# A change to a kernel

A Trainium2 kernel in Tile. Each change is traced through the code before it is run; then its result is given, and at the end why.

## The inputs

From the reference program:

~~~python
D_MODEL = 2048
BATCH = 1
SEQ = 256
DEPTH = 1
D_MIX = D_MODEL
GM_GROUPS = 8
GM_DIM = 128
GM_WIDTH = GM_GROUPS * GM_DIM
CHUNK = 128
NA_HEADS = 16
HEAD_DIM = 64
NA_WIDTH = NA_HEADS * HEAD_DIM
IN_WIDTH = 2 * GM_WIDTH + 3 * NA_WIDTH
GRID_W = 64
NA_ROWS = 8
NA_COLS = 16
N_KEYS = 128
N_EXPERTS = N_KEYS * N_KEYS
PEER_HEADS = 8
PEER_QDIM = 256
PEER_QHALF = PEER_QDIM // 2
PEER_TOPK = 16
PEER_CHUNK = 128
ALPHA = (2.0 * DEPTH) ** 0.25
BETA = (8.0 * DEPTH) ** -0.25
LN_EPS = 1e-5
kernel_name = "hymba_gmlp_natten_peer_deepnorm"
_first_inputs = setup_inputs
_narrow_inputs = setup_inputs
~~~

The reference program's inputs, by name, type and shape:

~~~text
x: float32 [1, 256, 2048]
w_in: float32 [1, 2048, 5120]
b_in: float32 [1, 5120]
v_norm_g: float32 [1, 1024]
v_norm_b: float32 [1, 1024]
w_spatial: float32 [1, 8, 128, 128]
b_spatial: float32 [1, 8, 128]
rpb: float32 [1, 16, 15, 31]
w_out: float32 [1, 2048, 2048]
b_out: float32 [1, 2048]
ln1_g: float32 [1, 2048]
ln1_b: float32 [1, 2048]
peer_wq: float32 [1, 2048, 2048]
peer_subkeys: float32 [1, 8, 2, 128, 128]
peer_u: float32 [1, 16384, 2048]
peer_v: float32 [1, 16384, 2048]
ln2_g: float32 [1, 2048]
ln2_b: float32 [1, 2048]
~~~

## The kernel

This version passes the check below.

~~~python
from contextlib import ExitStack
import numpy as np
import concourse.bass as bass
import concourse.tile as tile
from concourse import mybir
from concourse._compat import with_exitstack
F32 = mybir.dt.float32
F32R = mybir.dt.float32r
I32 = mybir.dt.int32
BF16 = mybir.dt.bfloat16
U32 = mybir.dt.uint32
AF = mybir.ActivationFunctionType
OP = mybir.AluOpType
AX = mybir.AxisListType
P = 128
T = 256
D = 2048
KD = D // P
GRP = 8
NH = 16
HD = 64
PH = 8
TK = 16
NKEY = 128
ALPHA = 2.0 ** 0.25
EPS = 1e-5
LOW = -3.0e38
RAW_BUFS = 5
LOOK = 3
MORE = 4
DENSE = 3
CAP = (49, 28, 28)
FIRST = (0, CAP[0], CAP[0] + CAP[1])
NB = sum(CAP)
VBUFS = 5
NONE = 128.0 * 200
LAST = 3
HEAD = 3
KEPT1 = 2
EARLY = 0
VEC_PER_UNIT = 0.64
class Unit:
    __slots__ = ("mm", "pre", "post", "early", "dest", "src")
    def __init__(self, mm, pre=None, post=None, early=None, dest=None):
        self.mm, self.pre, self.post, self.early, self.dest = mm, pre, post, early, dest
@with_exitstack
def tile_encoder_block(ctx: ExitStack, tc: tile.TileContext, a, out):
    nc = tc.nc
    vec, act, pool, pe = nc.vector, nc.scalar, nc.gpsimd, nc.tensor
    const = ctx.enter_context(tc.tile_pool(name="const", bufs=1))
    xsp = ctx.enter_context(tc.tile_pool(name="xsp", bufs=1))
    rawp = ctx.enter_context(tc.tile_pool(name="rawp", bufs=RAW_BUFS))
    hlp = ctx.enter_context(tc.tile_pool(name="hlp", bufs=LOOK + 1))
    dram = ctx.enter_context(tc.tile_pool(name="dram", bufs=1, space=bass.MemoryType.DRAM))
    psp = ctx.enter_context(tc.tile_pool(name="psp", bufs=1, space=bass.MemoryType.PSUM))
    ctx.enter_context(tc.manual_schedule())
    def bank(i):
        return psp.tile([P, 512], F32, name=f"bank{i}", tag=f"bank{i}")
    def const_tile(shape, name, dt=F32):
        return const.tile(shape, dt, name=name, tag=name)
    def load_const(name, shape, src):
        t = const_tile(shape, name)
        pool.dma_start(t, src)
        return t
    def row_bcast(ap1d, n):
        return bass.AP(tensor=ap1d.tensor, offset=ap1d.offset, ap=[[0, P], [1, n]])
    loads, units = [], []
    fin = {"rest": [], "rest1": []}
    def add_stream(src, us):
        assert len(us) == 2 * src.shape[0]
        for i, u in enumerate(us):
            u.src = (0, len(loads) + i // 2, i % 2)
        for r in range(src.shape[0]):
            loads.append(src[r])
        units.extend(us)
    state = dict(split=0, mm=0, load=0, out=0)
    raws, HL = {}, {}
    vraws = {}
    lanes = {}
    posts = []
    def emit_load():
        r = state["load"]
        if r >= len(loads):
            return
        raws[r] = [rawp.tile([P, 1024], F32, name="raw", tag="raw"), 2]
        if r >= 2:
            nc.sync.dma_start(raws[r][0], loads[r])
        elif r == 1:
            for q, h in ((0, 0), (1, 0), (1, 1), (0, 1)):
                nc.sync.dma_start(raws[q][0][:, h * 512:(h + 1) * 512], loads[q][:, h * 512:(h + 1) * 512])
        state["load"] += 1
    def emit_split():
        n = state["split"]
        if n >= len(units):
            return
        if units[n].early:
            units[n].early()
        kind, r, h = units[n].src
        src = vraws if kind else raws
        raw = src[r][0][:, h * 512:(h + 1) * 512]
        if units[n].dest:
            H, L = units[n].dest()
        else:
            p = hlp
            if more:
                p = more["p"] if more["n"] > LOOK else hlp
                more["n"] = (more["n"] + 1) % (LOOK + 1 + MORE)
            H = p.tile([P, 512], F32R, name="H", tag="H")
            L = p.tile([P, 512], F32R, name="L", tag="L")
        if len(H.shape) == 3:
            raw = raw.rearrange("p (k t) -> p k t", t=T)
        act.activation(H, raw, AF.Copy)
        vec.tensor_tensor(L, raw, H.bitcast(F32), op=OP.subtract)
        HL[n] = (H, L)
        state["split"] += 1
        src[r][1] -= 1
        if src[r][1] == 0:
            del src[r]
            if kind:
                emit_values()
            else:
                emit_load()
    more = {}
    credit = {"v": 0.0}
    def step_lanes():
        credit["v"] = min(credit["v"] + VEC_PER_UNIT, VEC_PER_UNIT)
        for key in list(lanes):
            if key[:2] == "to" and credit["v"] <= -0.6:
                continue
            q = lanes[key]
            while q:
                try:
                    credit["v"] -= next(q[0]) or 0.0
                    break
                except StopIteration:
                    q.pop(0)
            if not q:
                del lanes[key]
    def add_bg(key, gen):
        lanes.setdefault(key, []).append(gen)
    def drain_lanes():
        while lanes:
            step_lanes()
    def flush_posts():
        now = posts[:]
        del posts[:]
        for f in now:
            f()
    def run_units(upto):
        while state["mm"] < upto:
            n = state["mm"]
            ahead = 0
            while state["split"] < len(units):
                u = units[state["split"]]
                if state["split"] > n and ahead == 2 or not u.dest and state["out"] > LOOK + (MORE if more else 0):
                    break
                state["out"] += not u.dest
                ahead += 1
                emit_split()
            u = units[n]
            if u.pre:
                u.pre()
            H, L = HL.pop(n)
            state["out"] -= not u.dest
            if u.mm:
                u.mm(H, L)
            flush_posts()
            if u.post:
                posts.append(u.post)
            state["mm"] += 1
            step_lanes()
    xs = {}
    def new_x():
        xs["X"] = xsp.tile([P, KD, 2, T], F32R, name="xHL", tag="xHL")
        xs["H"], xs["L"] = xs["X"][:, :, 0, :], xs["X"][:, :, 1, :]
    new_x()
    def stationary_units(bank_of, finish):
        st = {}
        us = []
        for j in range(4):
            def pre(j=j):
                if j == 0:
                    st["ps"] = bank_of()
            def mm(H, L, j=j):
                ps = st["ps"]
                for i in range(4):
                    k = 4 * j + i
                    h, l = H[:, i * P:(i + 1) * P], L[:, i * P:(i + 1) * P]
                    pe.matmul(ps, lhsT=h, rhs=xs["X"][:, k].rearrange("p j t -> p (j t)"),
                              start=k == 0, stop=False)
                    pe.matmul(ps[:, T:], lhsT=l, rhs=xs["H"][:, k, :], start=False, stop=k == KD - 1)
            us.append(Unit(mm, pre=pre, post=(lambda: finish(st.pop("ps"))) if j == 3 else None))
        return us
    def moving_unit(sH, sL, dst, first, last, tbs=(0, 1)):
        def mm(H, L):
            for tb in tbs:
                h, l, ps = sH(tb), sL(tb), dst(tb)
                pe.matmul(ps, lhsT=h, rhs=H, start=first, stop=False)
                pe.matmul(ps, lhsT=l, rhs=H, start=False, stop=False)
                pe.matmul(ps, lhsT=h, rhs=L, start=False, stop=last)
        return mm
    pre_stack = ExitStack()
    prem = pre_stack.enter_context(tc.tile_pool(name="prem", bufs=1))
    mixH = prem.tile([P, KD, T], F32R, name="mixH")
    mixL = prem.tile([P, KD, T], F32R, name="mixL")
    res = prem.tile([P, 2, D], F32, name="res")
    q_stack = ExitStack()
    preq = q_stack.enter_context(tc.tile_pool(name="preq", bufs=1))
    qT = preq.tile([P, GRP, T], F32, name="qT")
    kT = preq.tile([P, GRP, T], F32, name="kT")
    val = preq.tile([P, 2, 1024], F32, name="val")
    vg = preq.tile([P, 2, 1024], F32, name="vg")
    uT = preq.tile([P, GRP, T], F32, name="uT")
    wsT = preq.tile([P, GRP, P], F32, name="wsT")
    bsb = preq.tile([P, GRP, P], F32, name="bsb")
    vng = preq.tile([P, 1024], F32, name="vng")
    vnb = preq.tile([P, 1024], F32, name="vnb")
    rr = {"n": 0}
    free_banks = [0, 1, 2, 7]
    def next_bank():
        i = free_banks[rr["n"] % 4]
        rr["n"] += 1
        return bank(i)
    def halves(ps, then):
        t = const.tile([P, T], F32, name="half", tag="w", bufs=3)
        act.activation(t, ps[:, T:], AF.Copy)
        then(ps[:, :T], t)
    def q_finish(b):
        def f(ps):
            def add(p, t):
                vec.scalar_tensor_tensor(t, p, binT[:, b:b + 1], t, op0=OP.add, op1=OP.add)
                vec.tensor_scalar(qT[:, b, :], t, HD ** -0.5, None, op0=OP.mult)
            halves(ps, add)
        return f
    def k_finish(b):
        def f(ps):
            halves(ps, lambda p, t: vec.scalar_tensor_tensor(kT[:, b, :], p, binT[:, 8 + b:9 + b], t,
                                                             op0=OP.add, op1=OP.add))
            if b == 0:
                add_bg("att1", pause(4))
            for h in range(2):
                add_bg("att%d" % h, attention(h, 2 * b + h))
        return f
    def u_finish(b):
        def f(ps):
            halves(ps, lambda p, t: vec.tensor_tensor(uT[:, b, :], p, t, op=OP.add))
            posts.append(lambda: act.activation(uT[:, b, :], uT[:, b, :], AF.Gelu, bias=binT[:, 16 + b:17 + b],
                                                scale=1.0))
        return f
    def moving_units(cg, dest, after):
        st = {}
        us = []
        def fin():
            for tb in range(2):
                vec.tensor_tensor(dest(tb), st[tb], st["b"], op=OP.add)
            if after:
                after()
        for k in range(KD):
            def pre(k=k):
                if k == 0:
                    st[0], st[1] = next_bank(), next_bank()
                    st["b"] = preq.tile([P, 512], F32, name="brow", tag="brow", bufs=1)
                    nc.sync.dma_start(st["b"], row_bcast(a["b_row"][cg], 512))
            us.append(Unit(
                moving_unit(lambda tb, k=k: xs["H"][:, k, tb * P:(tb + 1) * P],
                            lambda tb, k=k: xs["L"][:, k, tb * P:(tb + 1) * P],
                            lambda tb: st[tb], k == 0, k == KD - 1),
                pre=pre, post=fin if k == KD - 1 else None))
        return us
    def ln_scale(st, n):
        mv = const.tile([P, 2], F32, name="mv", tag="mv", bufs=2)
        vec.bn_aggr(mv, st[:, :n, :])
        sd = const.tile([P, 1], F32, name="sd", tag="sd", bufs=2)
        act.activation(sd, mv[:, 1:2], AF.Sqrt, bias=epst, scale=1.0)
        rs = const.tile([P, 1], F32, name="rs", tag="rs", bufs=2)
        vec.reciprocal(rs, sd)
        return mv, rs
    att_stack = ExitStack()
    attp = att_stack.enter_context(tc.tile_pool(name="attp", bufs=2))
    biases = {}
    def load_bias(h):
        if h < NH and h not in biases:
            t = attp.tile([P, 2, T], F32, name="abias", tag="abias", bufs=3)
            nc.sync.dma_start(t, a["bias"][h])
            biases[h] = t
    def attention(lane, h):
        j, o = h // 2, HD * (h % 2)
        sb, tb_ = (3, 4) if lane == 0 else (5, 6)
        load_bias(h)
        bt = biases[h]
        sc = bank(sb)
        for qb in range(2):
            pe.matmul(sc[:, qb * T:(qb + 1) * T], lhsT=qT[o:o + HD, j, qb * P:(qb + 1) * P],
                      rhs=kT[o:o + HD, j, :], start=True, stop=True)
        yield
        s2 = attp.tile([P, 2, T], F32, name="s2", tag="s2")
        mx = attp.tile([P, 2], F32, name="mx", tag="mx")
        sm = attp.tile([P, 2], F32, name="sm", tag="sm")
        for qb in range(2):
            vec.tensor_tensor_reduce(out=s2[:, qb, :], in0=sc[:, qb * T:(qb + 1) * T], in1=bt[:, qb, :],
                                     scale=1.0, scalar=LOW, op0=OP.add, op1=OP.max, accum_out=mx[:, qb:qb + 1])
        nm = attp.tile([P, 2], F32, name="nm", tag="nm")
        vec.tensor_scalar(nm, mx, -1.0, None, op0=OP.mult)
        load_bias(h + 2)
        yield
        for qb in range(2):
            act.activation(s2[:, qb, :], s2[:, qb, :], AF.Exp, bias=nm[:, qb:qb + 1], scale=1.0,
                           accum_out=sm[:, qb:qb + 1])
        yield
        rc = attp.tile([P, 2], F32, name="rc", tag="rc")
        vec.reciprocal(rc, sm)
        for qb in range(2):
            vec.tensor_scalar(s2[:, qb, :], s2[:, qb, :], rc[:, qb:qb + 1], None, op0=OP.mult)
        yield
        tp = bank(tb_)
        for qb in range(2):
            for kb in range(2):
                pe.transpose(tp[:, kb * T + qb * P:kb * T + (qb + 1) * P], s2[:, qb, kb * P:(kb + 1) * P], ident)
        yield
        pT = attp.tile([P, 2, T], F32, name="pT", tag="pT")
        act.activation(pT.rearrange("p k q -> p (k q)"), tp, AF.Copy)
        yield
        pv = bank(tb_)
        for kb in range(2):
            pe.matmul(pv[o:o + HD, :T], lhsT=val[:, kb, h * HD:(h + 1) * HD], rhs=pT[:, kb, :],
                      start=kb == 0, stop=kb == 1)
        yield
        act.activation(mixH[o:o + HD, GRP + j, :], pv[o:o + HD, :T], AF.Copy)
        yield
        vec.tensor_tensor(mixL[o:o + HD, GRP + j, :], pv[o:o + HD, :T],
                          mixH[o:o + HD, GRP + j, :].bitcast(F32), op=OP.subtract)
    def pause(n):
        for _ in range(n):
            yield
    def v_norm():
        for tb in range(2):
            act.activation(vg[:, tb, :], vg[:, tb, :], AF.Gelu)
        yield
        yield
        mr = []
        for tb in range(2):
            st = const.tile([P, 2, 6], F32, name="bst", tag="bst", bufs=2)
            for c in range(2):
                vec.bn_stats(st[:, c, :], vg[:, tb, c * 512:(c + 1) * 512])
                yield
            mr.append(ln_scale(st, 2))
        for tb in range(2):
            mv, rs = mr[tb]
            for c in range(2):
                s = slice(c * 512, (c + 1) * 512)
                vec.scalar_tensor_tensor(vg[:, tb, s], vg[:, tb, s], mv[:, 0:1], vng[:, s],
                                         op0=OP.subtract, op1=OP.mult)
                yield
                vec.scalar_tensor_tensor(vg[:, tb, s], vg[:, tb, s], rs, vnb[:, s], op0=OP.mult, op1=OP.add)
                yield
        yield from pause(12)
        for g in range(GRP):
            yield from spatial(g)
    def spatial(g):
        ps = bank(5 + g % 2)
        for n in range(2):
            pe.matmul(ps[:, n * P:(n + 1) * P], lhsT=vg[:, n, g * P:(g + 1) * P], rhs=wsT[:, g, :],
                      start=True, stop=True)
        yield
        sv = attp.tile([P, 2, P], F32, name="sv", tag="sv")
        vec.tensor_tensor(sv, ps[:, :T].rearrange("p (n q) -> p n q", n=2),
                          bsb[:, None, g, :].to_broadcast([P, 2, P]), op=OP.add)
        mx = attp.tile([P, T], F32, name="mixraw", tag="mixraw")
        vec.tensor_tensor(mx, sv.rearrange("p n q -> p (n q)"), uT[:, g, :], op=OP.mult)
        yield
        act.activation(mixH[:, g, :], mx, AF.Copy)
        yield
        vec.tensor_tensor(mixL[:, g, :], mx, mixH[:, g, :].bitcast(F32), op=OP.subtract)
        yield
    mixps = {}
    def wout_units(dcs, held=0):
        us = []
        for k in range(KD):
            keep = k >= KD - held
            for dc in dcs:
                def pre(k=k, dc=dc):
                    if k == 0:
                        for tb in range(2):
                            mixps[tb, dc] = bank((0, 1, 2, 7, 3, 4, 5, 6)[dc * 2 + tb])
                def mm(H, L, k=k, dc=dc, keep=keep):
                    def part(tbs):
                        moving_unit(lambda tb: mixH[:, k, tb * P:(tb + 1) * P],
                                    lambda tb: mixL[:, k, tb * P:(tb + 1) * P],
                                    lambda tb: mixps[tb, dc], k == 0, k == KD - 1, tbs)(H, L)
                    if keep:
                        part((0,))
                        fin["rest1"].append(lambda: part((1,)))
                    else:
                        part((0, 1))
                us.append(Unit(
                    mm, pre=pre,
                    dest=(lambda k=k: [lnp.tile([P, 512], F32R, name="%s%d" % (q, k)) for q in ("wH", "wL")]) if keep else None,
                    post=(lambda dc=dc: add_bg("mix", mix_done(dc))) if k == KD - 1 and not held else None))
        return us
    def mix_done(dc, tbs=(0, 1)):
        for tb in tbs:
            s = res[:, tb, dc * 512:(dc + 1) * 512]
            vec.tensor_tensor(s, mixps[tb, dc], s, op=OP.add)
            yield
            vec.bn_stats(x1st[tb][:, dc, :], s)
            yield
    x1st = {}
    scores = {}
    top = {}
    got = {}
    seen = {}
    def wq_finish(b):
        def f(ps):
            qs = topp.tile([P, T], F32, name="qs", tag="qs", bufs=2)
            halves(ps, lambda p, t: vec.tensor_tensor(qs, p, t, op=OP.add))
            def later():
                yield
                sp = bank(6)
                for tb in range(2):
                    pe.matmul(sp[:, tb * P:(tb + 1) * P], lhsT=qs[:, tb * P:(tb + 1) * P], rhs=subT[:, b, :],
                              start=True, stop=True)
                yield
                act.activation(scores["s"][:, :, b, :], sp[:, :T].rearrange("p (t n) -> p t n", t=2), AF.Copy)
                if b % 2 == 1:
                    for tb in range(2):
                        add_bg("topk", topk(tb, b // 2))
                yield
            add_bg("score", later())
        return f
    def count_seen(tb, h, c, A, B):
        yield from pause(5)
        for k in range(PH):
            pe.matmul(seen[tb][:, :NKEY], lhsT=A[:, k, :], rhs=B[:, k, :], start=h == 0 and c == 0 and k == 0,
                      stop=h == PH - 1 and c == 1 and k == PH - 1)
        got["seen"] = got.get("seen", 0) + 1
        yield
    def topk(tb, h):
        def tile_(shape, name, dt=F32):
            return topp.tile(shape, dt, name=name, tag="%s%d" % (name, tb), bufs=1)
        tv, ti, tif = tile_([P, 2, TK], "tv"), tile_([P, 2, TK], "ti", U32), tile_([P, 2, TK], "tif")
        for p in range(2):
            s = scores["s"][:, tb, 2 * h + p, :]
            s2 = tile_([P, NKEY], "s2k")
            vec.max(tv[:, p, 0:8], s)
            vec.max_index(ti[:, p, 0:8], tv[:, p, 0:8], s)
            vec.match_replace(out=s2, in_to_replace=tv[:, p, 0:8], in_values=s, imm_value=LOW)
            yield 0.7
            vec.max(tv[:, p, 8:16], s2)
            vec.max_index(ti[:, p, 8:16], tv[:, p, 8:16], s2)
            yield 0.5
        vec.tensor_copy(tif, ti)
        cand, cand2 = tile_([P, TK, TK], "cand"), tile_([P, TK * TK], "cand2")
        vec.tensor_tensor(cand, tv[:, 0, :, None].to_broadcast([P, TK, TK]),
                          tv[:, 1, None, :].to_broadcast([P, TK, TK]), op=OP.add)
        yield 0.45
        cf = cand.rearrange("p a b -> p (a b)")
        best = top["best"][:, tb, h, :]
        pos = tile_([P, TK], "pos", U32)
        vec.max(best[:, 0:8], cf)
        vec.max_index(pos[:, 0:8], best[:, 0:8], cf)
        yield 0.7
        vec.match_replace(out=cand2, in_to_replace=best[:, 0:8], in_values=cf, imm_value=LOW)
        vec.max(best[:, 8:16], cand2)
        yield 0.7
        vec.max_index(pos[:, 8:16], best[:, 8:16], cand2)
        pp = tile_([P, 2, TK], "pp", U32)
        vec.tensor_scalar(pp[:, 0, :], pos, 4, None, op0=OP.logical_shift_right)
        vec.tensor_scalar(pp[:, 1, :], pos, 15, None, op0=OP.bitwise_and)
        pf = tile_([P, 2, TK], "pf")
        vec.tensor_copy(pf, pp)
        yield 0.65
        for p in range(2):
            oh = cand if p == 0 else cand2.rearrange("p (a b) -> p a b", b=TK)
            vec.tensor_tensor(oh, pf[:, p, :, None].to_broadcast([P, TK, TK]),
                              iota[:, None, 0:TK].to_broadcast([P, TK, TK]), op=OP.is_equal)
            vec.tensor_tensor(oh, oh, tif[:, p, None, :].to_broadcast([P, TK, TK]), op=OP.mult)
            yield 0.7
            vec.tensor_reduce(top["i%d" % p][:, tb, h, :], oh, axis=AX.X, op=OP.add)
            yield 0.35
        if tb not in seen:
            seen[tb] = bank((2, 7)[tb])
        for c in range(2):
            s = slice(c * PH, (c + 1) * PH)
            A, B = [topp.tile([P, PH, NKEY], BF16, name="hot%d" % p, tag="hot%d" % p, bufs=4) for p in range(2)]
            for p, o in enumerate((A, B)):
                vec.tensor_tensor(o, iota[:, None, :].to_broadcast([P, PH, NKEY]),
                                  top["i%d" % p][:, tb, h, s, None].to_broadcast([P, PH, NKEY]), op=OP.is_equal)
                yield 1.1
            add_bg("seen", count_seen(tb, h, c, A, B))
            yield
        got[h] = got.get(h, 0) + 1
        if got[h] == 2:
            add_bg("gate", gate_head(h))
    tab = [dram.tile([NKEY * P + 1, 2 * P], F32, name="tab%d" % tb) for tb in range(2)]
    gate, put, hput = {}, {}, {0: [], 1: []}
    def after(i, js):
        for j in js:
            tc.add_manual_dep(i, j.name, mybir.DependencyInfo(mybir.DependencyClass.Sync, mybir.DependencyReason.DATA),
                              reason="the table's order")
    def apart(tb, i):
        tc.declare_no_dep(i, group="tab%d" % tb, reason="places that differ")
        tc.add_to_no_dep_group("tab%d" % tb, i)
        return i
    def zero_table():
        z = preq.tile([P, T], F32, name="zero", tag="zero")
        pool.memset(z, 0.0)
        for tb in range(2):
            nc.sync.dma_start(tab[tb][0:1, :], z[0:1, :])
        for c in range(16):
            for tb in range(2):
                yield from pause(4)
                nc.sync.dma_start(tab[tb][1 + c * 1024:1 + (c + 1) * 1024, 0:P].rearrange("(p r) t -> p r t", r=8),
                                  z[:, None, 0:P].to_broadcast([P, 8, P]))
    def gate_head(h):
        b = top["best"][:, :, h, :]
        e = topp.tile([P, 2, TK], F32, name="ge", tag="ge", bufs=2)
        vec.tensor_tensor(e, b, b[:, :, 0:1].to_broadcast([P, 2, TK]), op=OP.subtract)
        act.activation(e, e, AF.Exp)
        pl = topp.tile([P, 2, TK], F32, name="pl", tag="pl", bufs=2)
        for tb in range(2):
            vec.tensor_scalar(pl[:, tb], top["i0"][:, tb, h, :], float(2 * P), tcol, op0=OP.mult, op1=OP.add)
        vec.scalar_tensor_tensor(gate["i"][:, :, h, :], top["i1"][:, :, h, :], float(2 * P * P), pl, op0=OP.mult, op1=OP.add)
        yield
        sm = topp.tile([P, 2], F32, name="gs", tag="gs", bufs=2)
        vec.tensor_reduce(sm, e, axis=AX.X, op=OP.add)
        vec.reciprocal(sm, sm)
        vec.tensor_tensor(gate["g"][:, :, h, :], e, sm[:, :, None].to_broadcast([P, 2, TK]), op=OP.mult)
        yield
        now = {0: [], 1: []}
        for k in range(TK):
            for tb in range(2):
                i = apart(tb, pool.indirect_dma_start(
                    out=tab[tb].rearrange("e (t o) -> (e t) o", o=1),
                    out_offset=bass.IndirectOffsetOnAxis(ap=gate["i"][:, tb, h, k:k + 1], axis=0),
                    in_=gate["g"][:, tb, h, k:k + 1], in_offset=None, compute_op=OP.add).ins)
                now[tb].append(i)
        for tb in range(2):
            after(now[tb][0], put.get(tb, []))
            put[tb] = now[tb]
        top["done"] = top.get("done", 0) + 1
    def u_finish_block(b):
        def f(ps):
            held = {}
            def add(p, t):
                vec.tensor_tensor(t, p, t, op=OP.add)
                held["t"] = t
            halves(ps, add)
            def gelu():
                s = upp.tile([P, T], F32, name="hs", tag="hs", bufs=3)
                act.activation(s, held["t"], AF.Gelu)
                for tb in range(2):
                    hput[tb].append(apart(tb, nc.scalar.dma_start(tab[tb][1 + b * P:1 + (b + 1) * P, P:],
                                                                  s[:, tb * P:(tb + 1) * P]).ins))
                if b == NKEY - 1:
                    more_tabs()
            posts.append(gelu)
        return f
    lists = {}
    def make_lists():
        f = lp.tile([P, 2, NKEY], F32, name="f")
        for tb in range(2):
            vec.tensor_scalar(f[:, tb, :], seen[tb][:, :NKEY], 0.0, None, op0=OP.is_gt)
        vec.memset(f[:, :, :DENSE], 0.0)
        cls = lp.tile([P, 3, NKEY], BF16, name="cls")
        vec.tensor_tensor(cls[:, 0, :], f[:, 0, :], f[:, 1, :], op=OP.mult)
        for j in range(2):
            vec.tensor_tensor(cls[:, 1 + j, :], f[:, j, :], cls[:, 0, :], op=OP.subtract)
        yield 1.4
        yield
        sums = bank(2)
        for k in range(3):
            pe.matmul(sums[:, k * P:(k + 1) * P], lhsT=cls[:, k, :], rhs=ones, start=True, stop=True)
        yield
        tot = lp.tile([P, 3, P], BF16, name="tot")
        act.activation(tot.rearrange("p k b -> p (k b)"), sums[:, :3 * P], AF.Copy)
        yield
        yield
        place, count = bank(3), bank(7)
        for k in range(3):
            s = slice(k * P, (k + 1) * P)
            pe.matmul(place[:, s], lhsT=less, rhs=cls[:, k, :], start=True, stop=False)
            pe.matmul(place[:, s], lhsT=tot[:, k, :], rhs=less, start=False, stop=True)
        for k in range(3):
            pe.matmul(count[:, 16 * k:16 * k + 16], lhsT=tot[:, k, :], rhs=ones[:, :16], start=True, stop=True)
        yield
        w = [lp.tile([P, NKEY], F32, name="w%d" % k) for k in range(3)]
        for k in range(3):
            vec.scalar_tensor_tensor(w[k], place[:, k * P:(k + 1) * P], 128.0 * FIRST[k] - NONE, cls[:, k, :],
                                     op0=OP.add, op1=OP.mult)
        yield 0.9
        vec.tensor_tensor(w[0], w[0], w[1], op=OP.add)
        vec.scalar_tensor_tensor(w[0], w[0], NONE, w[2], op0=OP.add, op1=OP.add)
        wi, ws = [lp.tile([P, NKEY], I32, name="wi%d" % k) for k in range(2)], w[1:]
        vec.tensor_copy(wi[0], w[0])
        yield 0.7
        vec.tensor_scalar(wi[1], wi[0], 127, None, op0=OP.bitwise_and)
        vec.tensor_copy(ws[1], wi[1])
        vec.tensor_scalar(wi[0], wi[0], 7, None, op0=OP.logical_shift_right)
        vec.tensor_copy(ws[0], wi[0])
        yield 0.8
        over = lp.tile([P, 3], F32, name="over")
        for k in range(3):
            vec.tensor_scalar(over[:, k:k + 1], count[:, 16 * k:16 * k + 1], 128.0 * CAP[k], None, op0=OP.is_gt)
        om = lp.tile([P, 1], F32, name="om")
        vec.tensor_reduce(om, over, axis=AX.X, op=OP.max)
        vec.tensor_copy(lists["over"], om)
        yield 0.6
        col, row = ws
        L = bank(6)
        hot = {}
        def one_hot(b):
            A = lp.tile([P, P], BF16, name="hotA", tag="hotA", bufs=10)
            B = lp.tile([P, 2, NB], BF16, name="hotB", tag="hotB", bufs=10)
            vec.tensor_scalar(A, iota, row[:, b:b + 1], None, op0=OP.is_equal)
            vec.tensor_scalar(B[:, 0, :], iota[:, :NB], col[:, b:b + 1], rank, op0=OP.is_equal, op1=OP.mult)
            vec.tensor_scalar(B[:, 1, :], iota[:, :NB], col[:, b:b + 1], float(b), op0=OP.is_equal, op1=OP.mult)
            hot[b] = A, B
        for i in range(DENSE, NKEY + 8):
            if i < NKEY:
                one_hot(i)
            b = i - 8
            if b >= DENSE:
                A, B = hot.pop(b)
                pe.matmul(L[:, :2 * NB], lhsT=A, rhs=B.rearrange("p j c -> p (j c)"), start=b == DENSE, stop=b == NKEY - 1)
            yield 0.9
        la = lp.tile([P, NB], F32, name="la")
        act.activation(la, L[:, :NB], AF.Copy)
        yield
        lf = lp.tile([P, NB], F32, name="lf")
        vec.scalar_tensor_tensor(lf, L[:, NB:2 * NB], 128.0, la, op0=OP.mult, op1=OP.add)
        vec.tensor_scalar(lf, lf, float(NKEY * P), None, op0=OP.min)
        vec.tensor_copy(lists["tab"], lf)
        vec.tensor_scalar(lists["val"], lf, -1.0, 0.0, op0=OP.add, op1=OP.max)
        lists["ready"] = True
    def order():
        both, one, two = [[(h, FIRST[k] + c) for c in range(CAP[k])] for k, h in enumerate(((0, 1), (0,), (1,)))]
        seq = [((0, 1), -1 - b) for b in range(DENSE)]
        one = [x for y in zip(one, two) for x in y]
        m = len(both) - LAST
        for i in range(m):
            seq.append(both[i])
            seq += one[len(one) * i // m:len(one) * (i + 1) // m]
        return seq + both[m:]
    SEQ = order()
    vst = dict(load=0, tab=0, w=0)
    tabs, W, yps = {}, {}, {}
    def column(n, which):
        c = SEQ[n][1]
        return bass.IndirectOffsetOnAxis(ap=lists[which][:, c:c + 1], axis=0)
    def emit_values():
        n = vst["load"]
        if n >= len(SEQ):
            return
        vst["load"] += 1
        t = vp.tile([P, D], F32, name="vraw", tag="vraw", bufs=VBUFS)
        vraws[n] = [t, 4]
        b = -1 - SEQ[n][1]
        if b >= 0:
            nc.sync.dma_start(t, a["pv"][b * P:(b + 1) * P, :])
        else:
            pool.indirect_dma_start(out=t, out_offset=None, in_=a["pv"], in_offset=column(n, "val"))
    def emit_tab():
        n = vst["tab"]
        vst["tab"] += 1
        t = tabs[n] = vp.tile([P, 2, 2 * P], F32, name="tb", tag="tb", bufs=4)
        b = -1 - SEQ[n][1]
        for tb in SEQ[n][0]:
            if b >= 0:
                after(nc.sync.dma_start(t[:, tb, :], tab[tb][1 + b * P:1 + (b + 1) * P, :]).ins, put[tb] + [hput[tb][b]])
            else:
                assert len(hput[tb]) == NKEY
                i = pool.indirect_dma_start(out=t[:, tb, :], out_offset=None, in_=tab[tb], in_offset=column(n, "tab")).ins
                if n == DENSE:
                    after(i, put[tb] + hput[tb])
    def more_tabs():
        while vst["tab"] < min(vst["w"] + 3, len(SEQ)) and (SEQ[vst["tab"]][1] < 0 or len(hput[1]) == NKEY):
            emit_tab()
    def w_steps(n):
        hs = SEQ[n][0]
        s = slice(hs[0], hs[-1] + 1)
        def product():
            t = tabs[n]
            vec.tensor_tensor(t[:, s, P:], t[:, s, :P], t[:, s, P:], op=OP.mult)
        def high():
            W[n] = vp.tile([P, 2, 2, P], F32R, name="w", tag="wv", bufs=4)
            act.activation(W[n][:, 0, s, :], tabs[n][:, s, P:], AF.Copy)
        def low():
            vec.tensor_tensor(W[n][:, 1, s, :], tabs.pop(n)[:, s, P:], W[n][:, 0, s, :].bitcast(F32), op=OP.subtract)
            vst["w"] = n + 1
            more_tabs()
        return product, high, low
    def v_units():
        us = []
        places = [(n, dc) for n in range(len(SEQ) - LAST) for dc in range(4)]
        places += [(n, dc) for dc in range(4) for n in range(len(SEQ) - LAST, len(SEQ))]
        seen = set()
        todo = [[] for _ in places]
        def kept(i):
            if i < RAW_BUFS:
                t = rawp.tile([P, 1024], F32R, name="raw", tag="raw")
                return t[:, :512], t[:, 512:]
            return [endp.tile([P, 512], F32R, name="%s%d" % (q, i)) for q in "HL"]
        for n, dc in places:
            hs = SEQ[n][0]
            def pre(n=n, dc=dc):
                if n == 0:
                    for tb in range(2):
                        yps[tb, dc] = bank((4, 5, 6, 7, 2, 3, 0, 1)[dc * 2 + tb])
            def mm(H, L, n=n, dc=dc, hs=hs):
                def part(tb):
                    w = W[n]
                    moving_unit(lambda tb: w[:, 0, tb, :], lambda tb: w[:, 1, tb, :],
                                lambda tb: yps[tb, dc], n == 0, n == len(SEQ) - 1, (tb,))(H, L)
                part(hs[0])
                if n >= len(SEQ) - LAST:
                    fin["rest"].append((n, dc, lambda: part(1)))
                elif hs == (0, 1):
                    part(1)
            u = Unit(mm, pre=pre, dest=(lambda i=len(us) - len(places) + 4 * LAST: kept(i)) if n >= len(SEQ) - LAST else None,
                     post=(lambda dc=dc: fin["y"](dc)) if n == len(SEQ) - 1 else None)
            u.src = (1, n, dc)
            if n not in seen:
                seen.add(n)
                for back, f in zip((3, 1, 0), w_steps(n)):
                    todo[max(len(us) - back, 0)].append(f)
            us.append(u)
        for u, fs in zip(us, todo):
            u.early = (lambda fs=fs: [f() for f in fs]) if fs else None
        return us
    def interleave(blocks):
        us = [u for js in zip(*blocks[:HEAD]) for u in js]
        return us + [u for b in blocks[HEAD:] for u in b]
    def x_units(j):
        r = []
        for i in range(2):
            s = slice(4 * j + 2 * i, 4 * j + 2 * i + 2)
            r.append(Unit(None, dest=lambda s=s: [xs[q][:, s, :] for q in "HL"]))
        return r
    us = []
    for cg in range(2):
        us += moving_units(cg, lambda tb, cg=cg: vg[:, tb, cg * 512:(cg + 1) * 512],
                           (lambda: add_bg("vnorm", v_norm())) if cg == 1 else None)
    for j in range(4):
        add_stream(a["xT"][j:j + 1], x_units(j))
        add_stream(a["wv"][2 * j:2 * j + 2], us[4 * j:4 * j + 4])
    units[1:4] = [units[2], units[3], units[1]]
    add_stream(a["wv"][8:], us[16:])
    add_stream(a["wu"], [u for b in range(8) for u in stationary_units(next_bank, u_finish(b))])
    add_stream(a["wval"], [u for cg in range(2)
                           for u in moving_units(2 + cg, lambda tb, cg=cg: val[:, tb, cg * 512:(cg + 1) * 512], None)])
    add_stream(a["wqk"], [u for b in range(8) for fin in (q_finish(b), k_finish(b))
                          for u in stationary_units(next_bank, fin)])
    n_in = len(units)
    add_stream(a["wout01"], wout_units([0, 1]))
    for dc in (2, 3):
        add_stream(a["wout%d" % dc], wout_units([dc], KEPT1 if dc == 3 else 0))
    n_w1 = len(units)
    us = interleave([stationary_units(lambda b=b: bank((4, 3, 5)[b % 3]), wq_finish(b)) for b in range(16)])
    for i, u in enumerate(us[:EARLY]):
        u.dest = lambda i=i: [lnp.tile([P, 512], F32R, name="%s%d" % (q, i)) for q in ("qH", "qL")]
    add_stream(a["wq"], us)
    n_wq = len(units)
    add_stream(a["ut"], [u for b in range(NKEY) for u in stationary_units(lambda b=b: bank((0, 1, 4)[b % 3]), u_finish_block(b))])
    n_u = len(units)
    units.extend(v_units())
    n_v = len(units)
    for _ in range(RAW_BUFS):
        emit_load()
    ident = const_tile([P, P], "ident")
    iota = const_tile([P, P], "iota", BF16)
    dif = preq.tile([P, P], I32, name="dif", tag="dif")
    pool.iota(dif, pattern=[[1, P]], base=0, channel_multiplier=-1)
    pool.iota(iota, pattern=[[1, P]], base=0, channel_multiplier=0, allow_small_or_imprecise_dtypes=True)
    vec.tensor_scalar(ident, dif, 0.0, None, op0=OP.is_equal)
    less, ones = const_tile([P, P], "less", BF16), const_tile([P, P], "ones", BF16)
    vec.tensor_scalar(less, dif, 0.0, None, op0=OP.is_gt)
    vec.memset(ones, 1.0)
    tcol, rank = const_tile([P, 1], "tcol"), const_tile([P, 1], "rank")
    pool.iota(tcol, pattern=[[1, 1]], base=2 * P, channel_multiplier=1, allow_small_or_imprecise_dtypes=True)
    pool.iota(rank, pattern=[[1, 1]], base=1, channel_multiplier=1, allow_small_or_imprecise_dtypes=True)
    epst = const_tile([P, 1], "epst")
    vec.memset(epst, EPS)
    binT = load_const("binT", [P, 24], a["b_inT"])
    g1T = load_const("g1T", [P, KD], a["ln1_gT"])
    b1T = load_const("b1T", [P, KD], a["ln1_bT"])
    def prepare():
        yield from pause(10)
        nc.sync.dma_start(vng, row_bcast(a["vn_g"], 1024))
        yield from pause(6)
        nc.sync.dma_start(vnb, row_bcast(a["vn_b"], 1024))
        yield from pause(6)
        nc.sync.dma_start(wsT, a["w_sT"])
        yield from pause(6)
        nc.sync.dma_start(bsb.rearrange("p g q -> p (g q)"), row_bcast(a["b_s"], GRP * P))
        yield from pause(12)
        for tb in range(2):
            nc.sync.dma_start(res[:, tb, :], a["x"][tb * P:(tb + 1) * P, :])
            yield from pause(6)
        for h in range(2):
            load_bias(h)
        for c in range(4):
            s = slice(c * 512, (c + 1) * 512)
            br = preq.tile([P, 512], F32, name="brow2", tag="brow2", bufs=1)
            nc.sync.dma_start(br, row_bcast(a["b_out"][s], 512))
            yield from pause(5)
            for tb in range(2):
                vec.scalar_tensor_tensor(res[:, tb, s], res[:, tb, s], ALPHA, br, op0=OP.mult, op1=OP.add)
                yield
    add_bg("prep", prepare())
    add_bg("zero", zero_table())
    run_units(n_in)
    for tb in range(2):
        x1st[tb] = const.tile([P, 4, 6], F32, name="x1st%d" % tb, tag="x1st%d" % tb)
    run_units(n_in + 16)
    drain_lanes()
    att_stack.close()
    q_stack.close()
    lnp_stack = ExitStack()
    lnp = lnp_stack.enter_context(tc.tile_pool(name="lnp", bufs=1))
    run_units(n_w1 - 4)
    warm = const.tile([P, 1], F32, name="warm", tag="warm")
    act.activation(warm, epst, AF.Sqrt)
    run_units(n_w1)
    flush_posts()
    drain_lanes()
    new_x()
    x1d = dram.tile([P, 2, D], F32, name="x1d")
    for _ in mix_done(3, (0,)):
        pass
    mr = {0: ln_scale(x1st[0], 4)}
    nm = const.tile([P, 1], F32, name="nm1", tag="nm1")
    vec.scalar_tensor_tensor(nm, mr[0][0][:, 0:1], -1.0, mr[0][1], op0=OP.mult, op1=OP.mult)
    for c in range(4):
        s = slice(c * 512, (c + 1) * 512)
        act.activation(res[:, 0, s], res[:, 0, s], AF.Identity, bias=nm, scale=mr[0][1])
    for f in fin["rest1"]:
        f()
    for _ in mix_done(3, (1,)):
        pass
    mr[1] = ln_scale(x1st[1], 4)
    def ln1_norm(c):
        s = slice(c * 512, (c + 1) * 512)
        vec.tensor_scalar(res[:, 1, s], res[:, 1, s], mr[1][0][:, 0:1], mr[1][1], op0=OP.subtract, op1=OP.mult)
    def ln1_split(c):
        x1 = lnp.tile([P, 4, T], F32, name="x1", tag="x1", bufs=2)
        for h in range(2):
            ps = bank((0, 1, 2, 7)[(2 * c + h) % 4])
            for i in range(2):
                k = 4 * c + 2 * h + i
                for tb in range(2):
                    pe.transpose(ps[:, i * T + tb * P:i * T + (tb + 1) * P], res[:, tb, k * P:(k + 1) * P], ident)
            for i in range(2):
                k = 4 * c + 2 * h + i
                if i:
                    vec.tensor_scalar(x1[:, 2 * h + i, :], ps[:, i * T:(i + 1) * T], g1T[:, k:k + 1], b1T[:, k:k + 1],
                                      op0=OP.mult, op1=OP.add)
                else:
                    act.activation(x1[:, 2 * h + i, :], ps[:, i * T:(i + 1) * T], AF.Identity, bias=b1T[:, k:k + 1],
                                   scale=g1T[:, k:k + 1])
        for h in range(2):
            s, d = slice(2 * h, 2 * h + 2), slice(4 * c + 2 * h, 4 * c + 2 * h + 2)
            act.activation(xs["H"][:, d, :], x1[:, s, :], AF.Copy)
            vec.tensor_tensor(xs["L"][:, d, :], x1[:, s, :], xs["H"][:, d, :].bitcast(F32), op=OP.subtract)
    ln1_norm(0)
    for c in range(4):
        if c < 3:
            ln1_norm(c + 1)
        ln1_split(c)
        if c:
            run_units(n_w1 + HEAD * c)
    pool.dma_start(x1d, res)
    lnp_stack.close()
    pre_stack.close()
    up_stack = ExitStack()
    upp = up_stack.enter_context(tc.tile_pool(name="upp", bufs=1))
    more.update(p=up_stack.enter_context(tc.tile_pool(name="more", bufs=MORE)), n=0)
    gate["g"] = upp.tile([P, 2, PH, TK], F32, name="gate_g")
    gate["i"] = upp.tile([P, 2, PH, TK], U32, name="gate_i")
    for n, dt in (("tab", U32), ("val", U32)):
        lists[n] = upp.tile([P, NB], dt, name="list_" + n)
    lists["over"] = upp.tile([P, 1], I32, name="list_over")
    top_stack = ExitStack()
    topp = top_stack.enter_context(tc.tile_pool(name="topp", bufs=1))
    scores["s"] = topp.tile([P, 2, 16, NKEY], F32, name="scores")
    subT = topp.tile([P, 16, NKEY], F32, name="subT")
    pool.dma_start(subT, a["subT"])
    for n in ("best", "i0", "i1"):
        top[n] = topp.tile([P, 2, PH, TK], F32, name="top_" + n)
    run_units(n_wq)
    while top.get("done", 0) < PH or got.get("seen", 0) < 4 * PH:
        run_units(state["mm"] + 1)
    top_stack.close()
    vp_stack = ExitStack()
    vp = vp_stack.enter_context(tc.tile_pool(name="vp", bufs=1))
    lp_stack = ExitStack()
    lp = lp_stack.enter_context(tc.tile_pool(name="lp", bufs=1))
    add_bg("tolist", make_lists())
    while not lists.get("ready"):
        run_units(state["mm"] + 1)
    lp_stack.close()
    for _ in range(VBUFS):
        emit_values()
    more_tabs()
    run_units(n_u)
    y_st = {tb: const.tile([P, 4, 6], F32, name="yst%d" % tb, tag="x1st%d" % tb) for tb in range(2)}
    ys = {}
    def y_done(dc, tb):
        s = slice(dc * 512, (dc + 1) * 512)
        vec.scalar_tensor_tensor(ys["y"][:, tb, s], x1b[:, tb, s], ALPHA, yps[tb, dc], op0=OP.mult, op1=OP.add)
        yield
        vec.bn_stats(y_st[tb][:, dc, :], ys["y"][:, tb, s])
        yield
    def ln2(tb, spread):
        y, g2r, b2r = ys["y"], ys["g"], ys["b"]
        mv, rs = ln_scale(y_st[tb], 4)
        yield
        nm = const.tile([P, 1], F32, name="nm2", tag="nm2", bufs=2)
        vec.scalar_tensor_tensor(nm, mv[:, 0:1], -1.0, rs, op0=OP.mult, op1=OP.mult)
        for c in range(4):
            s = slice(c * 512, (c + 1) * 512)
            yc = y[:, tb, s]
            if c < spread:
                act.activation(yc, yc, AF.Identity, bias=nm, scale=rs)
                pool.tensor_tensor(yc, yc, g2r[:, s], op=OP.mult)
                pool.tensor_tensor(yc, yc, b2r[:, s], op=OP.add)
            else:
                vec.scalar_tensor_tensor(yc, yc, mv[:, 0:1], g2r[:, s], op0=OP.subtract, op1=OP.mult)
                vec.scalar_tensor_tensor(yc, yc, rs, b2r[:, s], op0=OP.mult, op1=OP.add)
            (nc.scalar if c % 2 else nc.sync).dma_start(out[tb * P:(tb + 1) * P, s], yc)
            yield
    def residual():
        yield from pause(24)
        for c in range(4):
            s = slice(c * 512, (c + 1) * 512)
            for j, n in enumerate(("ln1_g", "ln1_b")):
                pool.dma_start(gb1[:, j, s], row_bcast(a[n][s], 512))
                yield from pause(5)
            for tb in range(2):
                pool.dma_start(x1b[:, tb, s], x1d[:, tb, s])
                yield from pause(5)
        for tb in range(2):
            for c in range(4):
                s = slice(c * 512, (c + 1) * 512)
                for j, op in enumerate((OP.mult, OP.add)):
                    yield from pause(11)
                    vec.tensor_tensor(x1b[:, tb, s], x1b[:, tb, s], gb1[:, j, s], op=op)
        ys["y"] = gb1
        for c in range(4):
            s = slice(c * 512, (c + 1) * 512)
            for q in "gb":
                pool.dma_start(ys[q][:, s], row_bcast(a["ln2_" + q][s], 512))
                yield from pause(5)
    def y_ready(dc):
        add_bg("y", y_done(dc, 0))
    fin["y"] = y_ready
    run_units(n_u + 4 * DENSE)
    end_stack = ExitStack()
    endp = end_stack.enter_context(tc.tile_pool(name="endp", bufs=1))
    ends = xsp.tile([P, 2, 2, D], F32, name="yx", tag="xHL")
    gb1, x1b = ends[:, 0], ends[:, 1]
    ys["g"], ys["b"] = [endp.tile([P, D], F32, name=n) for n in ("g2r", "b2r")]
    add_bg("residual", residual())
    run_units(n_v - 4)
    act.activation(warm, epst, AF.Sqrt)
    run_units(n_v)
    flush_posts()
    add_bg("y", ln2(0, 2))
    rest = sorted(fin["rest"], key=lambda x: (x[1], x[0]))
    for i, (n, dc, f) in enumerate(rest):
        f()
        step_lanes()
        if i % LAST == LAST - 1 and dc < 3:
            add_bg("y", y_done(dc, 1))
    drain_lanes()
    for _ in y_done(3, 1):
        pass
    for _ in ln2(1, 1):
        pass
    flag = nc.values_load(lists["over"][0:1, 0:1], min_val=0, max_val=1)
    with tc.If(flag > 0):
        y = ys["y"]
        vec.memset(y, 0.0)
        with tc.For_i(0, NKEY, 1) as i:
            t = vp.tile([P, D], F32, name="vraw", tag="vraw", bufs=VBUFS)
            nc.sync.dma_start(t, a["pv"].rearrange("(b p) d -> b p d", p=P)[bass.ds(i, 1)].rearrange("a p d -> p (a d)"))
            g = vp.tile([P, 2, 2 * P], F32, name="tb", tag="tb", bufs=4)
            for tb in range(2):
                nc.sync.dma_start(g[:, tb, :], tab[tb][1:, :].rearrange("(b p) w -> b p w", p=P)[bass.ds(i, 1)]
                                  .rearrange("a p w -> p (a w)"))
            w = vp.tile([P, 2, 2, P], F32R, name="w", tag="wv", bufs=4)
            vec.tensor_tensor(g[:, :, P:], g[:, :, :P], g[:, :, P:], op=OP.mult)
            act.activation(w[:, 0, :, :], g[:, :, P:], AF.Copy)
            vec.tensor_tensor(w[:, 1, :, :], g[:, :, P:], w[:, 0, :, :].bitcast(F32), op=OP.subtract)
            for dc in range(4):
                s = slice(dc * 512, (dc + 1) * 512)
                H = hlp.tile([P, 512], F32R, name="H", tag="H")
                L = hlp.tile([P, 512], F32R, name="L", tag="L")
                act.activation(H, t[:, s], AF.Copy)
                vec.tensor_tensor(L, t[:, s], H.bitcast(F32), op=OP.subtract)
                for tb in range(2):
                    ps = bank(dc * 2 + tb)
                    moving_unit(lambda tb: w[:, 0, tb, :], lambda tb: w[:, 1, tb, :], lambda tb: ps, True, True, (tb,))(H, L)
                    vec.tensor_tensor(y[:, tb, s], y[:, tb, s], ps, op=OP.add)
        for tb in range(2):
            for dc in range(4):
                s = slice(dc * 512, (dc + 1) * 512)
                vec.scalar_tensor_tensor(y[:, tb, s], x1b[:, tb, s], ALPHA, y[:, tb, s], op0=OP.mult, op1=OP.add)
                vec.bn_stats(y_st[tb][:, dc, :], y[:, tb, s])
            for _ in ln2(tb, 0):
                pass
    end_stack.close()
    vp_stack.close()
    up_stack.close()
def _layout(i):
    f = np.ascontiguousarray
    x = i["x"].reshape(T, D)
    w_in, b_in = i["w_in"][0], i["b_in"][0]
    r = {}
    r["x"] = f(x)
    r["xT"] = f(x.T.reshape(4, 4, P, T).transpose(0, 2, 1, 3)).reshape(4, P, 1024)
    def stream(u):
        return f(u.reshape(-1, 2, P, 512).transpose(0, 2, 1, 3)).reshape(-1, P, 1024)
    def blocks(w, interleaved=False):
        n = w.shape[1] // P
        u = w.reshape(4, 4, P, n, P).transpose(3, 0, 2, 1, 4).reshape(n, 4, P, 512)
        if interleaved:
            head = u[:HEAD].transpose(1, 0, 2, 3).reshape(-1, P, 512)
            u = np.concatenate([head, u[HEAD:].reshape(-1, P, 512)])
        return stream(u)
    def columns(w):
        return w.reshape(KD, P, -1, 512).transpose(2, 0, 1, 3)
    qk = w_in[:, 2048:4096].reshape(D, 2, GRP, P).transpose(0, 2, 1, 3).reshape(D, 2048)
    r["wqk"] = blocks(qk)
    r["wval"] = stream(columns(w_in[:, 4096:5120]))
    r["wv"] = stream(columns(w_in[:, 1024:2048]))
    r["wu"] = blocks(w_in[:, :1024])
    r["b_inT"] = f(np.concatenate([b_in[2048:4096], b_in[:1024]]).reshape(24, P).T)
    r["b_row"] = f(np.concatenate([b_in[1024:2048], b_in[4096:5120]]).reshape(4, 512))
    r["vn_g"], r["vn_b"] = f(i["v_norm_g"][0]), f(i["v_norm_b"][0])
    r["w_sT"] = f(i["w_spatial"][0].transpose(2, 0, 1))
    r["b_s"] = f(i["b_spatial"][0].reshape(GRP * P))
    t = np.arange(T)
    row, col = t // 64, t % 64
    cs = np.clip(col - 8, 0, 48)
    ro = row[None, :] - row[:, None] + 7
    co = col[None, :] - col[:, None] + 15
    inside = (col[None, :] >= cs[:, None]) & (col[None, :] < cs[:, None] + 16)
    bias = i["rpb"][0][:, ro, np.clip(co, 0, 30)]
    bias[:, ~inside] = -1.0e30
    r["bias"] = f(bias.reshape(NH, 2, P, T).transpose(0, 2, 1, 3))
    wo = i["w_out"][0].reshape(KD, P, 4, 512).transpose(0, 2, 1, 3)
    r["wout01"], r["wout2"], r["wout3"] = stream(wo[:, :2]), stream(wo[:, 2]), stream(wo[:, 3])
    r["b_out"] = f(i["b_out"][0])
    r["ln1_g"], r["ln1_b"] = f(i["ln1_g"][0]), f(i["ln1_b"][0])
    r["ln1_gT"], r["ln1_bT"] = f(i["ln1_g"][0].reshape(KD, P).T), f(i["ln1_b"][0].reshape(KD, P).T)
    r["ln2_g"], r["ln2_b"] = f(i["ln2_g"][0]), f(i["ln2_b"][0])
    r["wq"] = blocks(i["peer_wq"][0], True)
    r["subT"] = f(i["peer_subkeys"][0].reshape(16, NKEY, P).transpose(2, 0, 1))
    u = i["peer_u"][0].reshape(P, NKEY, 2, 8, P).transpose(1, 2, 4, 3, 0)
    r["ut"] = f(u).reshape(2 * NKEY, P, 1024)
    r["pv"] = f(i["peer_v"][0].reshape(P, NKEY, D).transpose(1, 0, 2)).reshape(NKEY * P, D)
    return r
def kernel(**inputs):
    import concourse.bacc as bacc
    from concourse.bass_utils import run_bass_kernel_spmd
    arrays = _layout({k: np.asarray(v) for k, v in inputs.items()})
    nc = bacc.Bacc("TRN2", target_bir_lowering=False, num_devices=1)
    a = {n: nc.dram_tensor("in_" + n, v.shape, mybir.dt.from_np(v.dtype), kind="ExternalInput").ap()
         for n, v in arrays.items()}
    out = nc.dram_tensor("out_y", (T, D), F32, kind="ExternalOutput").ap()
    with tile.TileContext(nc) as tc:
        tile_encoder_block(tc, a, out)
    r = run_bass_kernel_spmd(nc, [{"in_" + n: v for n, v in arrays.items()}], core_ids=[0])
    return r.results[0]["out_y"].reshape(1, T, D)
~~~

## The check

Each version is built for the chip and then run in the instruction-level simulator with its race detector on. The run must end, and the outputs must be finite and agree with the reference within bounds. A version can fail by a data race, a semaphore race, a deadlock, NaN or inf, wrong values, a read of memory that it has not written, or a refusal by the build. The simulator fills memory that was never written with NaN and refuses most reads of bytes that still belong to an earlier tile. Tile gives a tile its slot at its first write; tiles of one tag take their slots in the order in which the code first writes them, while other ready work may be reordered; a deadlock over slots is found when the kernel is built.

## Change 1, to the kernel above

~~~diff
--- before.py
+++ after.py
@@ -411,10 +411,10 @@
     seen = {}
     def wq_finish(b):
         def f(ps):
-            qs = topp.tile([P, T], F32, name="qs", tag="qs", bufs=2)
+            qs = topp.tile([P, T], F32, name="qs", tag="qs", bufs=5)
             halves(ps, lambda p, t: vec.tensor_tensor(qs, p, t, op=OP.add))
             def later():
-                yield
+                yield from pause(4)
                 sp = bank(6)
                 for tb in range(2):
                     pe.matmul(sp[:, tb * P:(tb + 1) * P], lhsT=qs[:, tb * P:(tb + 1) * P], rhs=subT[:, b, :],
@@ -425,7 +425,7 @@
                     for tb in range(2):
                         add_bg("topk", topk(tb, b // 2))
                 yield
-            add_bg("score", later())
+            add_bg("score%d" % (b % 3), later())
         return f
     def count_seen(tb, h, c, A, B):
         yield from pause(5)
@@ -566,7 +566,7 @@
         for j in range(2):
             vec.tensor_tensor(cls[:, 1 + j, :], f[:, j, :], cls[:, 0, :], op=OP.subtract)
         yield 1.4
-        yield
+        yield from pause(5)
         sums = bank(2)
         for k in range(3):
             pe.matmul(sums[:, k * P:(k + 1) * P], lhsT=cls[:, k, :], rhs=ones, start=True, stop=True)
@@ -898,8 +898,11 @@
     while not lists.get("ready"):
         run_units(state["mm"] + 1)
     lp_stack.close()
-    for _ in range(VBUFS):
-        emit_values()
+    def first_values():
+        for _ in range(VBUFS):
+            emit_values()
+            yield from pause(7)
+    add_bg("values", first_values())
     more_tabs()
     run_units(n_u)
     y_st = {tb: const.tile([P, 4, 6], F32, name="yst%d" % tb, tag="x1st%d" % tb) for tb in range(2)}
~~~

### Trace

1. Inventory of the diff.
 - Hunk 1: `qs` (pool `topp`, tag `qs`, [128,256] F32, 1 KiB per partition) goes from 2 to 5 buffers. `later()` yields four times instead of once before `sp = bank(6)`, its matmuls and the copy into `scores["s"]`.
 - Hunk 2: the single lane `score` becomes `score0`, `score1`, `score2`, chosen by `b % 3`.
 - Hunk 3: in `make_lists`, one yield before `sums = bank(2)` becomes five.
 - Hunk 4: the five initial `emit_values()` calls move into a lane `values`, eight steps apart. They touch tag `vraw` (5 buffers) and `vst["load"]`. `more_tabs()` is now called before any of them.

2. Space for `qs`. In bytes per partition, `topp` holds:
 - scores 16384, subT 8192, three `top_` tiles 3072;
 - qs 5 x 1024 = 5120;
 - the topk scratch 2 x 3264 = 6528;
 - hot0 and hot1 2 x 4 x 2048 = 16384;
 - the gate scratch, under 1 KiB.

 That is about 56 KiB. Alongside stand xsp 32 KiB, rawp 20, hlp 16, more 16, upp about 6 and const about 6. The total is near 152 KiB against roughly 208 usable on trn2, so the growth fits.

3. Three lanes, one bank. Question: can lane `score1` write a new bank 6 tile while `score0` has not yet issued its read? Count units from the start of `wq`.
 - `interleave` places the last units of blocks 0, 1, 2 at units 9, 10, 11. `run_units(n_w1 + HEAD * c)` stops after unit 8, so every `wq_finish` runs after `topp` is opened.
 - A post of unit n is flushed in unit n+1, before `step_lanes()`. Block 0 therefore enters at unit 10 and yields at 10, 11, 12, 13. Its matmuls come at 14 and its copy at 15.
 - Block 1 has its matmuls at 15 and copy at 16; block 2 at 16 and 17.
 - In unit 15 both lanes act. `for key in list(lanes)` follows insertion order, so `score0` issues `act.activation(scores["s"]...` before `score1` calls `bank(6)`. In unit 16 `score1` copies before `score2` writes.
 - Each bank 6 tile therefore has its read issued before the next tile's first write. The write waits for that read through the tile release, and no cycle forms on PE or ACT.

4. Later blocks. Block 3 ends at unit 15 and is flushed at 16, where `score0` still holds the exhausted generator of block 0. The `while q` loop meets `StopIteration`, pops it and takes block 3's first yield in the same step. Its matmuls come at 20 and its copy at 21. Block 4 is flushed at 20, with matmuls at 24; block 5 has them at 28. From there the blocks are four units apart with a two-unit window on bank 6, so reordering of the dict after a `del` has no effect. Block 15 ends at 63, is flushed at 64, and its matmuls are at 68.

5. Could `topk` read a score that is not yet written? It is added only by an odd b, after that b's copy. The even partner's copy was issued earlier: 15 before 16 for h=0, 17 before 21 for h=1, then four units before. Tile orders the vector read after both ACT writes to the same tile. This closes on those numbers.

6. Lifetime of `qs`. At most three are pending in the head: blocks 0, 1, 2 between units 12 and 14. Block 5 reuses block 0's slot at unit 24, long after the matmuls of unit 14 were issued. Five buffers are more than enough.

7. Closing of `topp`. The loop runs until `top["done"]` is 8 and `got["seen"]` is 32. Both need every topk, and each topk needs its two score copies, so no `later()` remains when `top_stack.close()` runs.

8. `make_lists`. `f` reads `seen[tb]` (banks 2 and 7) on VectorE before the pause, and `cls` is written before it too. `sums` takes bank 2 after those reads, as a tile of the same tag. Bank 6 for `L` comes after the last score copy. The u blocks use banks 0, 1, 4. Four more units of waiting change no operand.

9. Does the delay push the lists past the units? The loop `while not lists.get("ready")` must end before splits reach `n_u`, because a value unit indexes `vraws[0]`.
 - A topk has 18 yields of total cost 11.4. At 0.64 per unit with the -0.6 threshold this takes about 18 units, so 16 of them take 288. The start moves from unit 16 to 17, so they end near 305; counting and gates carry this to about 320.
 - `make_lists` has 133 steps of 0.9, about 187 units, plus some 20. It is ready near unit 530.
 - `n_u` is 64 + 512 = 576. Splits run at most about eight ahead, so `vraws[0]` is looked up near 568. A margin of some 38 units remains.

10. The lane `values`. `lists["ready"]` is set near 530, and the first `step_lanes()` after that emits value 0. The others follow about 8, 16, 24 and 32 units later, the last near 562. The key does not start with `to`, so the credit test never holds it. Question: what if the lane were late for value 1? When the fourth split of value 0 is made, `emit_split` itself calls `emit_values()`, which takes the next n from the same `vst["load"]`. The order of n cannot break, and the total stays five plus the values consumed, which fits five slots.

11. Queue order on SP. `more_tabs()` now issues the loads of tabs 0 to 2 (`w+3` limits it) ahead of values 0 to 2. These wait on `put[tb] + [hput[tb][b]]`, DMAs issued from the Pool and ACT queues that depend on gate data and on u blocks 0 to 2, all already issued. None needs a value load, so the SP queue only waits. On Pool, values 3 and 4 read `lists["val"]`, written before `ready`. The tab gather for n=3 needs `vst["w"]` of at least 1 and all `hput`, so it still comes after value 4 is issued.

12. Weighing. No new read precedes its writer, and no operand, engine or dtype changes. The riskiest access is the write of bank 6 by `score1` in the same unit as `score0`'s read. It is closed by the insertion-order walk in `for key in list(lanes)` together with the one-unit spacing of the head blocks. Next is the look-up `src[r][0]` for value 0, closed by about 38 units of slack. The forecast is a pass.

Verdict before the run: it passes the check (chance of passing: 90 in 100).

### Result

The version passed the check.

## Why change 1 passed

A near version deadlocked:

~~~text
DeadlockException: Deadlock detected!
Tile qs_4146 (needed by I-4149, InstTensorTensor from kernel.py::415) is waiting for a slot of tag 'qs' (without tag= or offset=, a tile's tag is its name) of pool 'topp' (bufs=2); all of that tag's slots are held by qs_4019, qs_4076.
Tile raw_4172 (needed by I-4173, InstDMACopy from kernel.py::87) is waiting for a slot of tag 'raw' (without tag= or offset=, a tile's tag is its name) of pool 'rawp' (bufs=5); all of that tag's slots are held by raw_4008, raw_4039, raw_4065, raw_4100, raw_4135.
[cut]
~~~

From that version to this one:

~~~diff
--- before.py
+++ after.py
@@ -412,5 +412,5 @@
     def wq_finish(b):
         def f(ps):
-            qs = topp.tile([P, T], F32, name="qs", tag="qs", bufs=2)
+            qs = topp.tile([P, T], F32, name="qs", tag="qs", bufs=5)
             halves(ps, lambda p, t: vec.tensor_tensor(qs, p, t, op=OP.add))
             def later():
@@ -426,5 +426,5 @@
                         add_bg("topk", topk(tb, b // 2))
                 yield
-            add_bg("score", later())
+            add_bg("score%d" % (b % 3), later())
         return f
     def count_seen(tb, h, c, A, B):
~~~

The place most easily broken is the `qs` tile under the longer `pause(4)`. VectorE writes `qs` in its program order, and a slot frees only after the block's matmuls, which `later()` issues units afterwards.

The near version shares this pause but runs `add_bg("score", later())` in one lane with `bufs=2`. Each generator takes six steps there, while blocks end every four units, so the backlog grows. Counted from the start of `wq`, block b's matmuls come at unit 14+6b and its `qs` write at 4+4b for b≥3. Block 5 writes at 24 and needs block 3's slot, freed at 32. At unit 24 only units up to 31 are split; `vec.tensor_tensor(L, ...)` for unit 32 stands behind the blocked I-4149. PE cannot pass unit 32, so the matmuls never come.

The message fits. The ids place qs_4019, qs_4076 and qs_4146 about four units apart (likely blocks 3, 4 and 5), and raw_4172 waits on raw_4008, likely the load of units 32 and 33.

Here `"score%d" % (b % 3)` gives each block its own four-unit delay, and `bufs=5` covers the three pending at units 12 to 14. That a tile waits while all slots of its tag are held is the message's; that the readers holding them cannot run is read from the code's order.

On a chip. No chip run of this version is shown, and a pass in the simulator leaves that open.

The trace in hindsight. Steps 4 and 6 decided it: three lanes keep at most three `qs` tiles pending, and block 5 reuses a slot read at unit 14.

Steps 1 and 10 are false on the spacing of the values. "eight steps apart" and "8, 16, 24 and 32 units later, the last near 562" should be seven: `yield from pause(7)` spends its first yield in the emitting step, giving 7, 14, 21 and 28, so near 558 on the trace's own start of 530. The conclusion stands.

The pass settles the space, the bank 6 order and the unit budget estimated in step 9 for the simulator. No step rested on left-out lines.

To carry over. When a background lane gains pauses, compare its steps per generator with the rate at which work is added, and check that a tile's slot frees before the writing engine's later work is needed to reach the freeing instruction.
